# Two-block transformer forward pass with streamed, split-precision weight chunks

A Trainium2 kernel in Tile, and a series of changes to it. Each change is traced through the code, then its result is given.

The kernel streams 313 weight chunks of 128 by 1024 by DMA into eight `raw` slots and splits each into a high part `whi` on ACT and a low part `wlo` on DVE. `take` hands out 128-column pieces, eight to a chunk, and `mm3` adds three matmuls per product into a PSUM bank. When a bank is complete its evict function runs on DVE, ACT or both. The evicts that end a stage update the residual `h[m]` and call `nxt.block(m)`, which prepares the split input (except for the last norm) and the sums of squares of the next norm. Temporaries come from the pool `tp` with one to three slots per tag. `tc.manual_schedule()` keeps each engine's instructions in code order, and Tile adds the waits for data and for slots.

## The inputs

The reference program's inputs, by name, type and shape:

~~~text
x: float32 [1, 256, 1024]
p: float32 [2, 1, 256, 256]
norm_mix: float32 [2, 1024]
norm_ffn: float32 [2, 1024]
norm_ple: float32 [2, 1024]
norm_final: float32 [1024]
da_w_qkv: float32 [1, 1024, 3072]
da_w_o: float32 [1, 1024, 1024]
da_lambda_q1: float32 [1, 64]
da_lambda_k1: float32 [1, 64]
da_lambda_q2: float32 [1, 64]
da_lambda_k2: float32 [1, 64]
da_subln: float32 [1, 128]
na_w_qkv: float32 [1, 1024, 3072]
na_b_qkv: float32 [1, 3072]
na_rpb: float32 [1, 16, 15, 31]
na_w_o: float32 [1, 1024, 1024]
ffn_w_gate: float32 [2, 1024, 2816]
ffn_w_up: float32 [2, 1024, 2816]
ffn_w_down: float32 [2, 2816, 1024]
ple_w_proj: float32 [2, 256, 1024]
ple_w_gate: float32 [2, 1024, 1024]
meta_tokens_2: float32 [16, 1024]
norm_mix_g_2: float32 [1, 1024]
w_in_2: float32 [1, 1024, 3080]
b_f_2: float32 [1, 8]
conv_w_2: float32 [1, 3, 512]
out_norm_g_2: float32 [1, 1024]
w_out_2: float32 [1, 1024, 1024]
norm_mlp_g_2: float32 [1, 1024]
w_ff1_2: float32 [1, 1024, 4096]
w_ff2_2: float32 [1, 4096, 1024]
final_norm_g_2: float32 [1024]
~~~

## The kernel

This version passes the check below. Parts that the changes do not touch are left out, as marked.

~~~python
from contextlib import ExitStack
import concourse.bass as bass
import concourse.tile as tile
from concourse import mybir
from concourse._compat import with_exitstack
F32 = mybir.dt.float32
F32R = mybir.dt.float32r
AF = mybir.ActivationFunctionType
ALU = mybir.AluOpType
AX = mybir.AxisListType
PSUM = bass.MemoryType.PSUM
D = 1024
T = 256
NK = 8
FH = 2816
NFB = FH // 128
NMETA = 16
L2 = T + NMETA
NHALF = 313
RAWB = 8
HB = 6
LA = HB - 2
VEC = {}
def _vec_layout():
    o = 0
    for name, n in (
        ("nmix0", 8), ("nmix1", 8), ("nffn0", 8), ("nffn1", 8), ("nple0", 8), ("nple1", 8),
        ("nfin", 8), ("nmix2", 8), ("nmlp2", 8), ("nfin2", 8), ("subln", 1), ("bq", 8), ("bk", 8),
        ("ong", 8), ("cw", 12), ("bf", 1), ("lam", 4),
    ):
        VEC[name] = (o, n)
        o += n
    return o
NVEC = _vec_layout()
C_ID, C_DIST, C_MASK, C_IND, NCST = 0, 128, 640, 1184, 1186
class WeightStream:
    def __init__(self, nc, W, rawp, hp):
        self.nc, self.W, self.rawp, self.hp = nc, W, rawp, hp
        self.plan = []
        self.raw, self.parts = {}, {}
        self.ndma = self.nconv = 0
    def load_to(self, n):
        while self.ndma < min(n, NHALF):
            j = self.ndma
            t = self.rawp.tile([128, 1024], F32, tag="raw", name=f"raw{j}")
            self.nc.sync.dma_start(out=t, in_=self.W[j])
            self.raw[j] = t
            self.ndma += 1
    def conv_to(self, n):
        nc = self.nc
        while self.nconv < min(n, NHALF):
            j = self.nconv
            self.load_to(j + 1)
            raw = self.raw.pop(j)
            hi = self.hp.tile([128, 1024], F32R, tag="whi", name=f"whi{j}")
            lo = self.hp.tile([128, 1024], F32R, tag="wlo", name=f"wlo{j}")
            nc.scalar.copy(out=hi, in_=raw)
            nc.vector.tensor_tensor(out=lo, in0=raw, in1=hi.bitcast(F32), op=ALU.subtract)
            self.parts[j] = (hi, lo)
            self.nconv += 1
            self.load_to(self.nconv + RAWB)
    def take(self, src, n=1):
        i = len(self.plan)
        j, s = divmod(i, 8)
        assert s + n <= 8
        for q in range(n):
            name, layer, r, c = src
            self.plan.append((name, layer, r, c + 128 * q))
        self.conv_to(j + 1 + LA)
        for old in [q for q in self.parts if q < j]:
            del self.parts[old]
        hi, lo = self.parts[j]
        return hi[:, 128 * s:128 * (s + n)], lo[:, 128 * s:128 * (s + n)]
@with_exitstack
def tile_two_block_transformer(
# ... lines 76 to 86 left out
):
    nc = tc.nc
    pe, act, dve, pool = nc.tensor, nc.scalar, nc.vector, nc.gpsimd
    rawp = ctx.enter_context(tc.tile_pool(name="rawp", bufs=RAWB))
    hp = ctx.enter_context(tc.tile_pool(name="hp", bufs=HB))
    cp = ctx.enter_context(tc.tile_pool(name="cp", bufs=1))
    xp = ctx.enter_context(tc.tile_pool(name="xp", bufs=2))
    tp = ctx.enter_context(tc.tile_pool(name="tp", bufs=3))
    mmp = ctx.enter_context(tc.tile_pool(name="mmp", bufs=5, space=PSUM))
    axp = ctx.enter_context(tc.tile_pool(name="axp", bufs=3, space=PSUM))
    ws = WeightStream(nc, W, rawp, hp)
    def mm_bank(name="mm"):
        return mmp.tile([128, 512], F32, tag="mm", name=name)
    def aux_bank(name="aux"):
        return axp.tile([128, 512], F32, tag="aux", name=name)
    def tmp(tag, n=T, dt=F32, bufs=None):
        return tp.tile([128, n], dt, tag=tag, name=tag, **({"bufs": bufs} if bufs else {}))
    ctx.enter_context(tc.manual_schedule())
    pin = cp.tile([128, 2, 2, T], F32, name="pin")
    nc.sync.dma_start(out=pin[:, 0], in_=pT[0])
    ws.load_to(2)
    vec = cp.tile([128, NVEC], F32, name="vec")
    nc.sync.dma_start(out=vec, in_=vecs)
    h = [cp.tile([128, T], F32, name=f"h{k}") for k in range(NK)]
    for k in range(NK):
        nc.sync.dma_start(out=h[k], in_=xT[k])
    cs = cp.tile([128, C_DIST], F32, name="cs")
    nc.sync.dma_start(out=cs, in_=cst[:, :C_DIST])
    ws.load_to(5)
    ind = cp.tile([128, 2], F32, name="ind")
    nc.sync.dma_start(out=ind, in_=cst[:, C_IND:C_IND + 2])
    nc.sync.dma_start(out=pin[:, 1], in_=pT[1])
    meta = cp.tile([128, NK, NMETA], F32, name="meta")
    nc.sync.dma_start(out=meta, in_=metaT)
    ws.load_to(RAWB)
    ident = cs[:, C_ID:C_ID + 128]
    ones = cp.tile([128, 128], F32, name="ones")
    dve.memset(ones, 1.0)
    onesn = cp.tile([128, 2], F32, name="onesn")
    dve.memset(onesn, 1.0 / D)
    mhalf = cp.tile([128, 8], F32, name="mhalf")
    pool.memset(mhalf, -0.5)
    def V(name, k=0):
        o, n = VEC[name]
        return vec[:, o + k:o + k + 1]
    def mm3(ps, w, x, start, stop):
        wh, wl = w
        xh, xl = x
        pe.matmul(out=ps, lhsT=wh, rhs=xh, start=start, stop=False)
        pe.matmul(out=ps, lhsT=wl, rhs=xh, start=False, stop=False)
        pe.matmul(out=ps, lhsT=wh, rhs=xl, start=False, stop=stop)
    def gemm_steps(nk, cols, src, rhs, evict, first=4, n=T):
        nm = len(cols)
        groups = [list(range(min(first, nm)))] + [[m] for m in range(first, nm)]
        for g in groups:
            banks = {m: mm_bank(f"mm{m}") for m in g}
            for k in range(nk):
                for m in g:
                    def step(k=k, m=m, banks=banks):
                        name, layer, c = src(cols[m])
                        mm3(banks[m][:, :n], ws.take((name, layer, 128 * k, c)), rhs(k),
                            k == 0, k == nk - 1)
                        if k == nk - 1:
                            evict(m, banks[m])
                    yield step
    def run(steps, hooks=None):
        for i, s in enumerate(steps):
            s()
            if hooks and i in hooks:
                hooks[i]()
    class Norm:
        def __init__(self, g, eps, last=False):
            self.g, self.eps = g, eps
            self.acc = tmp("acc", bufs=2)
            self.x = {}
            self.last = last
        def block(self, k):
            if not self.last:
                self.x[k] = split_scaled(h[k], V(self.g, k), f"x{k}")
            self.sumsq(k)
        def sumsq(self, k):
            if k == 0:
                act.activation(out=self.acc, in_=h[k], func=AF.Square)
            else:
                sq = tmp("sq", bufs=2)
                act.activation(out=sq, in_=h[k], func=AF.Square)
                dve.tensor_tensor(out=self.acc, in0=self.acc, in1=sq, op=ALU.add)
        def col(self):
            self.r = col_rstd(self.acc, self.eps)
            self.dg = diag(self.r)
        def bcast(self):
            ps = bcast_mm(self.dg)
            self.rb = cp.tile([128, T], F32, tag="rb", name="rb", bufs=2)
            act.copy(out=self.rb, in_=ps[:, :T])
            return ps
        def rhs(self, k):
            return self.x[k]
    def split_scaled(src, gcol, tag, n=T):
        xh = xp.tile([128, L2], F32R, tag=f"h{tag}", name=f"h{tag}")
        xl = xp.tile([128, L2], F32R, tag=f"l{tag}", name=f"l{tag}")
        split_into(xh[:, :n], xl[:, :n], src, gcol)
        return xh[:, :n], xl[:, :n]
    def split_into(xh, xl, src, gcol):
        act.activation(out=xh, in_=src, func=AF.Copy, scale=gcol)
        dve.scalar_tensor_tensor(out=xl, in0=src, scalar=gcol, in1=xh.bitcast(F32),
                                 op0=ALU.mult, op1=ALU.subtract)
    def col_ms(acc):
        ps = aux_bank("colps")
        for tb in range(2):
            pe.matmul(out=ps[:, 2 * tb:2 * tb + 2], lhsT=acc[:, 128 * tb:128 * tb + 128],
                      rhs=onesn, start=True, stop=True)
        return ps[:, 0:4:2]
    def rpow(m, n=2, tag="rc"):
        r = cp.tile([128, 8], F32, tag=tag, name=tag, bufs=4)
        pool.tensor_tensor(out=r[:, :n], in0=m[:, :n], in1=mhalf[:, :n], op=ALU.pow)
        return r
    def col_rstd(acc, eps):
        ms = col_ms(acc)
        m = cp.tile([128, 8], F32, tag="mc", name="mc", bufs=4)
        dve.tensor_scalar(out=m[:, :2], in0=ms, scalar1=eps, scalar2=None, op0=ALU.add)
        return rpow(m)
    def diag(r):
        dg = tmp("dg", bufs=2)
        for tb in range(2):
            dve.tensor_scalar(out=dg[:, 128 * tb:128 * tb + 128], in0=ident,
                              scalar1=r[:, tb:tb + 1], scalar2=None, op0=ALU.mult)
        return dg
    def bcast_mm(dg):
        ps = aux_bank("bps")
        for tb in range(2):
            s = slice(128 * tb, 128 * tb + 128)
            pe.matmul(out=ps[:, s], lhsT=ones, rhs=dg[:, s], start=True, stop=True)
        return ps
    def transpose(out, in_):
        k = in_.shape[0]
        pe.transpose(out=out, in_=in_, identity=ident[:k, :k])
    proj = [cp.tile([128, T], F32, name=f"proj{k}") for k in range(NK)]
    def ple_proj(i):
        ph = tp.tile([128, 2, T], F32R, tag="ph", name="ph", bufs=1)
        pl = tp.tile([128, 2, T], F32R, tag="pl", name="pl", bufs=1)
        act.copy(out=ph, in_=pin[:, i])
        dve.tensor_tensor(out=pl, in0=pin[:, i], in1=ph.bitcast(F32), op=ALU.subtract)
        def evict(m, ps):
            act.copy(out=proj[m], in_=ps[:, :T])
        run(gemm_steps(2, range(8), lambda c: ("ple_w_proj", i, 128 * c),
                       lambda k: (ph[:, k], pl[:, k]), evict, first=1))
    def ffn(i, nm, nxt):
        with ExitStack() as es:
            fp = es.enter_context(tc.tile_pool(name=f"ffn{i}", bufs=1))
# ... lines 236 to 238 left out
            def evict(m, ps):
                w, b = order[m]
                if w == "ffn_w_gate":
                    g1 = tmp("t1")
                    dve.tensor_tensor(out=g1, in0=ps[:, :T], in1=nm.rb, op=ALU.mult)
                    s = tmp("t2")
                    act.activation(out=s, in_=g1, func=AF.Silu)
                    st[b] = s
                else:
                    hd = tmp("t3")
                    dve.tensor_tensor(out=hd, in0=ps[:, :T], in1=st.pop(b), op=ALU.mult)
                    hh = fp.tile([128, T], F32R, name=f"hh{b}")
                    hl = fp.tile([128, T], F32R, name=f"hl{b}")
                    act.copy(out=hh, in_=hd)
                    dve.tensor_tensor(out=hl, in0=hd, in1=hh.bitcast(F32), op=ALU.subtract)
                    hid[b] = (hh, hl)
            run(gemm_steps(NK, order, lambda c: (c[0], i, 128 * c[1]), nm.rhs, evict),
                {9: nm.col, 19: nm.bcast})
            def evict2(m, ps):
                t = tmp("t1")
                dve.tensor_tensor(out=t, in0=ps[:, :T], in1=nm.rb, op=ALU.mult)
                dve.tensor_tensor(out=h[m], in0=h[m], in1=t, op=ALU.add)
                nxt.block(m)
            run(gemm_steps(NFB, range(NK), lambda c: ("ffn_w_down", i, 128 * c),
                           lambda k: hid[k], evict2))
    def ple(i, nm, nxt):
        def evict(m, ps):
            g1 = tmp("t1")
            dve.tensor_tensor(out=g1, in0=ps[:, :T], in1=nm.rb, op=ALU.mult)
            s = tmp("t2")
            act.activation(out=s, in_=g1, func=AF.Sigmoid)
            t = tmp("t3")
            dve.tensor_tensor(out=t, in0=s, in1=proj[m], op=ALU.mult)
            dve.tensor_tensor(out=h[m], in0=h[m], in1=t, op=ALU.add)
            nxt.block(m)
        run(gemm_steps(NK, range(NK), lambda c: ("ple_w_gate", i, 128 * c), nm.rhs, evict),
            {9: nm.col, 19: nm.bcast})
    def out_proj(name, layer, parts, nxt):
        def evict(m, ps):
            dve.tensor_tensor(out=h[m], in0=ps[:, :T], in1=h[m], op=ALU.add)
            nxt.block(m)
        return gemm_steps(NK, range(NK), lambda c: (name, layer, 128 * c),
                          lambda k: parts[k], evict)
    def take_n(it, n):
        for _ in range(n):
            s = next(it, None)
            if s is None:
                return
            s()
    def v_natural(name, nm, evict):
        banks = [[mm_bank(f"v{tb}{n}") for n in range(2)] for tb in range(2)]
        for k in range(NK):
            xh, xl = nm.rhs(k)
            for n in range(2):
                wh, wl = ws.take((name, 0, 128 * k, 2 * D + 512 * n), 4)
                for tb in range(2):
                    s = slice(128 * tb, 128 * tb + 128)
                    ps = banks[tb][n]
                    pe.matmul(out=ps, lhsT=xh[:, s], rhs=wh, start=(k == 0), stop=False)
                    pe.matmul(out=ps, lhsT=xh[:, s], rhs=wl, start=False, stop=False)
                    pe.matmul(out=ps, lhsT=xl[:, s], rhs=wh, start=False, stop=(k == NK - 1))
            if k == 2:
                nm.col()
# ... lines 302 to 306 left out
    def diff_attention(nm, nxt):
        with ExitStack() as es:
            ap = es.enter_context(tc.tile_pool(name="da", bufs=3))
            dist = ap.tile([128, 2, T], F32, name="dist", bufs=1)
# ... lines 311 to 313 left out
            lp = ap.tile([128, 2], F32, name="lp", bufs=1)
# ... lines 315 to 317 left out
            le = ap.tile([128, 2], F32, name="le", bufs=1)
            act.activation(out=le, in_=lps[:, :2], func=AF.Exp)
            lam = ap.tile([128, 1], F32, name="lam", bufs=1)
# ... lines 321 to 323 left out
            sub8 = ap.tile([128, 1], F32, name="sub8", bufs=1)
            dve.tensor_scalar(out=sub8, in0=V("subln"), scalar1=1.0 - lam_init, scalar2=None,
                              op0=ALU.mult)
            vt = [ap.tile([128, D], F32, name=f"v{tb}", bufs=1) for tb in range(2)]
            def evict_v(tb, n, ps):
                act.activation(out=vt[tb][:, 512 * n:512 * n + 512], in_=ps, func=AF.Copy,
                               scale=nm.r[:, tb:tb + 1])
            v_natural("da_w_qkv", nm, evict_v)
            rb8 = ap.tile([128, T], F32, name="rb8", bufs=1)
            act.mul(out=rb8, in_=nm.rb, mul=-0.125)
            S = {}
            def project(i):
                qt = ap.tile([128, T], F32, tag="q", name="q")
                kt = ap.tile([128, T], F32, tag="k", name="k")
                def evict(m, ps):
                    dve.tensor_tensor(out=(qt, kt)[m], in0=ps[:, :T], in1=(rb8, nm.rb)[m],
                                      op=ALU.mult)
                run(gemm_steps(NK, range(2), lambda c: ("da_w_qkv", 0, D * c + 128 * i), nm.rhs,
                               evict, first=1))
                S[i] = dict(q=qt, k=kt)
            def scores(i):
                s = S[i]
                bt = ap.tile([128, 2, T], F32, tag="bt", name="bt", bufs=2)
                act.mul(out=bt, in_=dist, mul=2.0 ** -(i + 1))
                mn = ap.tile([128, 4], F32, tag="mn", name="mn")
                sm = ap.tile([128, 4], F32, tag="sm", name="sm")
# ... lines 350 to 356 left out
                for qb in range(2):
                    e = ap.tile([128, 2, T], F32, tag="e", name="e", bufs=4)
# ... lines 359 to 368 left out
            def combine(i):
                s = S[i]
                rc = ap.tile([128, 4], F32, tag="rcp", name="rcp")
                dve.reciprocal(out=rc, in_=s["sm"])
                c1 = ap.tile([128, 2], F32, tag="c1", name="c1")
                dve.tensor_scalar(out=c1, in0=rc[:, 1:4:2], scalar1=lam, scalar2=None, op0=ALU.mult)
                s["a"] = []
                for qb in range(2):
                    e = s["e"][qb]
                    act.activation(out=e[:, 1], in_=e[:, 1], func=AF.Copy, scale=c1[:, qb:qb + 1])
                    a = ap.tile([128, T], F32, tag="a", name="a", bufs=4)
# ... lines 380 to 382 left out
            def trans(i):
                s = S[i]
                ps = aux_bank("T")
                for qb in range(2):
                    for kb in range(2):
                        transpose(ps[:, kb * T + 128 * qb:kb * T + 128 * qb + 128],
                                  s["a"][qb][:, 128 * kb:128 * kb + 128])
                aT = ap.tile([128, 2, T], F32, tag="aT", name="aT", bufs=2)
                act.copy(out=aT, in_=ps.rearrange("p (a b) -> p a b", a=2))
                s["aT"] = aT
            def av(i):
# ... lines 394 to 401 left out
                ss = ap.tile([128, 2], F32, tag="ss", name="ss")
# ... lines 403 to 407 left out
                m = ap.tile([128, 2], F32, tag="ms", name="ms")
# ... lines 409 to 411 left out
                on = ap.tile([128, T], F32, tag="on", name="on", bufs=2)
# ... lines 413 to 418 left out
            def outT_(i):
                s = S.pop(i)
                ps = aux_bank("oT")
                for qb in range(2):
                    sl = slice(128 * qb, 128 * qb + 128)
                    transpose(ps[:, sl], s["on"][:, sl])
                o[i] = split_scaled(ps[:, :T], sub8, f"x{i}")
            wo = out_proj("da_w_o", 0, o, nxt)
            H = 8
# ... lines 428 to 443 left out
    def nbr_attention(nm, nxt):
        with ExitStack() as es:
            ap = es.enter_context(tc.tile_pool(name="na", bufs=3))
            vt = [ap.tile([128, D], F32, name=f"v{tb}", bufs=1) for tb in range(2)]
            bv = ap.tile([128, D], F32, name="bv", bufs=1)
            nc.sync.dma_start(out=bv, in_=bvb)
            bias = {}
            def load_bias(hd):
                b = ap.tile([128, 2, T], F32, tag="nb", name="nb", bufs=4)
                nc.sync.dma_start(out=b, in_=nab[hd])
                bias[hd] = b
            for hd in range(2):
                load_bias(hd)
            bq8 = ap.tile([128, NK], F32, name="bq8", bufs=1)
# ... lines 458 to 460 left out
            def evict_v(tb, n, ps):
                sl = slice(512 * n, 512 * n + 512)
                dve.scalar_tensor_tensor(out=vt[tb][:, sl], in0=ps, scalar=nm.r[:, tb:tb + 1],
                                         in1=bv[:, sl], op0=ALU.mult, op1=ALU.add)
            v_natural("na_w_qkv", nm, evict_v)
            S = {}
            def project(j):
                qt = ap.tile([128, T], F32, tag="q", name="q")
                kt = ap.tile([128, T], F32, tag="k", name="k")
                def evict(m, ps):
                    t = tmp("t1")
                    dve.tensor_tensor(out=t, in0=ps[:, :T], in1=nm.rb, op=ALU.mult)
                    if m == 0:
                        act.activation(out=qt, in_=t, func=AF.Identity, scale=0.125,
                                       bias=bq8[:, j:j + 1])
                    else:
                        act.activation(out=kt, in_=t, func=AF.Identity, bias=V("bk", j))
# ... lines 478 to 483 left out
            def scores(j):
                s = S[j]
                mx = ap.tile([128, 4], F32, tag="mn", name="mx")
                nx = ap.tile([128, 4], F32, tag="nx", name="nx")
                sm = ap.tile([128, 4], F32, tag="sm", name="sm")
                rc = ap.tile([128, 4], F32, tag="rcp", name="rcp")
                for hh in range(2):
                    b = bias.pop(2 * j + hh)
                    ps = aux_bank("sc")
                    e = ap.tile([128, 2, T], F32, tag="e", name="e", bufs=4)
# ... lines 494 to 512 left out
            def combine(j):
                s = S[j]
                dve.reciprocal(out=s["rc"], in_=s["sm"])
                for hh in range(2):
                    e = s["e"][hh]
                    for qb in range(2):
                        c = 2 * hh + qb
                        dve.tensor_scalar(out=e[:, qb], in0=e[:, qb], scalar1=s["rc"][:, c:c + 1],
                                          scalar2=None, op0=ALU.mult)
            def trans(j):
                s = S[j]
                s["aT"] = {}
                for hh in range(2):
                    ps = aux_bank("T")
                    for qb in range(2):
                        for kb in range(2):
                            transpose(ps[:, kb * T + 128 * qb:kb * T + 128 * qb + 128],
                                      s["e"][hh][:, qb, 128 * kb:128 * kb + 128])
                    aT = ap.tile([128, 2, T], F32, tag="aT", name="aT", bufs=4)
                    act.copy(out=aT, in_=ps.rearrange("p (a b) -> p a b", a=2))
                    s["aT"][hh] = aT
            o = {}
            def av(j):
# ... lines 536 to 542 left out
                xh = xp.tile([128, L2], F32R, tag=f"hx{j}", name=f"hx{j}")
                xl = xp.tile([128, L2], F32R, tag=f"lx{j}", name=f"lx{j}")
                act.copy(out=xh[:, :T], in_=ps[:, :T])
                dve.tensor_tensor(out=xl[:, :T], in0=ps[:, :T], in1=xh[:, :T].bitcast(F32),
                                  op=ALU.subtract)
                o[j] = (xh[:, :T], xl[:, :T])
            wo = out_proj("na_w_o", 0, o, nxt)
            H = 8
            for i in range(H + 2):
                if i < H:
                    project(i)
                else:
                    take_n(wo, (12, 12)[i - H])
                if 0 <= i - 2 < H:
# ... lines 557 to 564 left out
    class Norm2(Norm):
        def __init__(self):
            super().__init__("nfin", 1e-6)
            self.acc2 = tmp("acc2", bufs=1)
            self.gg = cp.tile([128, NK], F32, name="gg")
            o1, o2 = VEC["nfin"][0], VEC["nmix2"][0]
            dve.tensor_tensor(out=self.gg, in0=vec[:, o1:o1 + NK], in1=vec[:, o2:o2 + NK],
                              op=ALU.mult)
            for k in range(NK):
                xh = xp.tile([128, L2], F32R, tag=f"hx{k}", name=f"hx{k}")
                xl = xp.tile([128, L2], F32R, tag=f"lx{k}", name=f"lx{k}")
                split_into(xh[:, :NMETA], xl[:, :NMETA], meta[:, k], V("nmix2", k))
                self.x[k] = (xh, xl)
            accm = tmp("accm", 128, bufs=1)
            dve.memset(accm, 0.0)
            mq = tmp("mq", 128, bufs=1)
            act.activation(out=mq, in_=meta.rearrange("p k t -> p (k t)"), func=AF.Square)
            dve.tensor_reduce(out=accm[:, :NMETA], in_=mq.rearrange("p (k t) -> p t k", k=NK),
                              axis=AX.X, op=ALU.add)
            ps = aux_bank("colm")
            pe.matmul(out=ps[:, :2], lhsT=accm, rhs=onesn, start=True, stop=True)
            m = cp.tile([128, 8], F32, tag="mc", name="mcm", bufs=4)
            dve.tensor_scalar(out=m[:, :1], in0=ps[:, 0:1], scalar1=1e-5, scalar2=None, op0=ALU.add)
            r = rpow(m, 1)
            dg = tmp("dg", bufs=2)
            dve.tensor_scalar(out=dg[:, :128], in0=ident, scalar1=r[:, 0:1], scalar2=None,
                              op0=ALU.mult)
            ps = aux_bank("bm")
            pe.matmul(out=ps[:, :128], lhsT=ones, rhs=dg[:, :128], start=True, stop=True)
            self.R = cp.tile([128, L2], F32, name="R")
            act.copy(out=self.R[:, :NMETA], in_=ps[:, :NMETA])
        def block(self, k):
            xh, xl = self.x[k]
            split_into(xh[:, NMETA:], xl[:, NMETA:], h[k], self.gg[:, k:k + 1])
            self.sumsq(k)
            sq = self.acc2 if k == 0 else tmp("sq", bufs=2)
            act.activation(out=sq, in_=h[k], func=AF.Square, scale=V("nfin", k))
            if k:
                dve.tensor_tensor(out=self.acc2, in0=self.acc2, in1=sq, op=ALU.add)
        def col(self):
            self.r = col_rstd(self.acc, self.eps)
            ms2 = col_ms(self.acc2)
            m = cp.tile([128, 8], F32, tag="mc", name="mc2", bufs=4)
            dve.tensor_tensor(out=m[:, :2], in0=ms2, in1=self.r[:, :2], op=ALU.mult)
            dve.tensor_tensor(out=m[:, :2], in0=m[:, :2], in1=self.r[:, :2], op=ALU.mult)
            dve.tensor_scalar(out=m[:, :2], in0=m[:, :2], scalar1=1e-5, scalar2=None, op0=ALU.add)
            r2 = rpow(m)
            dve.tensor_tensor(out=r2[:, :2], in0=r2[:, :2], in1=self.r[:, :2], op=ALU.mult)
            self.dg = diag(r2)
            self.dg1 = diag(self.r)
        def bcast(self):
            ps = bcast_mm(self.dg)
            act.copy(out=self.R[:, NMETA:], in_=ps[:, :T])
            ps = bcast_mm(self.dg1)
            self.rb = cp.tile([128, T], F32, tag="rb", name="rb1", bufs=2)
            act.copy(out=self.rb, in_=ps[:, :T])
    def mixer2(nm, nxt):
        with ExitStack() as es:
            ap = es.enter_context(tc.tile_pool(name="fa", bufs=2))
            mask = ap.tile([128, 2, L2], F32, name="mask", bufs=1)
            nc.sync.dma_start(out=mask, in_=cst[:, C_MASK:C_MASK + 2 * L2].rearrange(
                "p (a b) -> p a b", a=2))
            R8 = ap.tile([128, T], F32, name="R8", bufs=1)
            R2 = ap.tile([128, L2], F32, name="R2", bufs=1)
            cum = ap.tile([32, L2], F32, name="cum", bufs=1)
            cumq = ap.tile([128, 2, 8], F32, name="cumq", bufs=1)
            S = {j: {} for j in range(4)}
            o = {}
            QK = {"k": 512, "q": 0, "v": 1024, "f": 1536, "b": 1544, "c": 2056, "u": 2568}
            def after_bcast():
                nm.bcast()
                act.mul(out=R8, in_=nm.R[:, NMETA:], mul=-0.125)
                act.activation(out=R2, in_=nm.R, func=AF.Square)
            def gate(ps):
                def t(nm_):
                    return ap.tile([32, L2], F32, tag=nm_, name=nm_, bufs=1)
                z, e, w, w2, acc = t("fz"), t("fe"), t("fw"), t("fw2"), t("facc")
                dve.tensor_tensor(out=z, in0=ps[:32, :L2], in1=nm.R[:32], op=ALU.mult)
                dve.tensor_scalar(out=z, in0=z, scalar1=V("bf")[:32], scalar2=None, op0=ALU.add)
                dve.tensor_scalar(out=e, in0=z, scalar1=-1.0, scalar2=None, op0=ALU.mult)
                dve.tensor_tensor(out=e, in0=e, in1=z, op=ALU.min)
                act.activation(out=e, in_=e, func=AF.Exp)
                dve.tensor_scalar(out=w, in0=e, scalar1=2.0, scalar2=None, op0=ALU.add)
                dve.reciprocal(out=w, in_=w)
                dve.tensor_tensor(out=w, in0=w, in1=e, op=ALU.mult)
                dve.tensor_tensor(out=w2, in0=w, in1=w, op=ALU.mult)
                dve.tensor_scalar(out=acc, in0=w2, scalar1=1.0 / 15, scalar2=1.0 / 13,
                                  op0=ALU.mult, op1=ALU.add)
                for c in (11, 9, 7, 5, 3, 1):
                    dve.tensor_tensor(out=acc, in0=acc, in1=w2, op=ALU.mult)
                    dve.tensor_scalar(out=acc, in0=acc, scalar1=1.0 / c, scalar2=None, op0=ALU.add)
                dve.scalar_tensor_tensor(out=acc, in0=acc, scalar=2.0, in1=w, op0=ALU.mult,
                                         op1=ALU.mult)
                dve.scalar_tensor_tensor(out=acc, in0=z, scalar=0.0, in1=acc, op0=ALU.min,
                                         op1=ALU.subtract)
                dve.memset(w, 1.0)
                dve.tensor_tensor_scan(out=cum, data0=w, data1=acc, initial=0.0, op0=ALU.mult,
                                       op1=ALU.add)
            def cum_cols():
                ps = aux_bank("cq")
                for qb in range(2):
                    c0 = NMETA + 128 * qb
                    pe.transpose(out=ps[:, 32 * qb:32 * qb + 32], in_=cum[:, c0:c0 + 128],
                                 identity=ident[:32, :32])
                dve.tensor_copy(out=cumq, in_=ps[:, :64].rearrange("p (a b) -> p a b", a=2)[:, :, :8])
            def evict_qkv(what, j, ps):
# ... lines 671 to 673 left out
                elif what == "k":
                    s["k"] = ap.tile([128, L2], F32, tag="k", name="k")
                    dve.tensor_tensor(out=s["k"], in0=ps[:, :L2], in1=nm.R, op=ALU.mult)
                elif what == "q":
                    s["q"] = ap.tile([128, T], F32, tag="q", name="q")
                    dve.tensor_tensor(out=s["q"], in0=ps[:, NMETA:L2], in1=R8, op=ALU.mult)
                else:
                    s["vT"] = ap.tile([128, L2], F32, tag="vT", name="vT")
                    dve.tensor_tensor(out=s["vT"], in0=ps[:, :L2], in1=nm.R, op=ALU.mult)
            def rhs_all(k):
                xh, xl = nm.x[k]
                return xh, xl
            def src(c):
                what, j = c
                return ("w_in_2", 0, (QK[what] + 128 * j) if what != "f" else -1)
            def project(items, first, hooks=None):
                run(gemm_steps(NK, items, src, rhs_all,
                               lambda m, ps: evict_qkv(items[m][0], items[m][1], ps),
                               first=first, n=L2), hooks)
            def v_trans(j):
                s = S[j]
                ps = aux_bank("vt")
                for i, (a, b) in enumerate(((16, 144), (144, 272), (0, 16))):
                    pe.transpose(out=ps[:b - a, 128 * i:128 * i + 128], in_=s["vT"][:, a:b],
                                 identity=ident)
                v = ap.tile([128, 3, 128], F32, tag="v", name="v")
                act.copy(out=v[:, :2], in_=ps[:, :256].rearrange("p (a b) -> p a b", a=2))
                act.copy(out=v[:16, 2], in_=ps[:16, 256:384])
                s["v"] = v
            def scores(j):
                s = S[j]
                mn = ap.tile([128, 4], F32, tag="mn", name="mn")
                s["sm"] = ap.tile([128, 4], F32, tag="sm", name="sm")
                s["e"] = {}
                for hh in range(2):
# ... lines 709 to 720 left out
                    for qb in range(2):
# ... lines 722 to 724 left out
                        dk = ap.tile([128, L2], F32, tag="dk", name="dk", bufs=3)
# ... lines 726 to 728 left out
                        e = ap.tile([128, L2], F32, tag="e", name="e", bufs=6)
# ... lines 730 to 735 left out
            def trans(j):
# ... lines 737 to 739 left out
                for hh in range(2):
# ... lines 741 to 747 left out
                    aT = ap.tile([128, 384], F32, tag="aT", name="aT", bufs=3)
                    act.copy(out=aT, in_=ps[:, :384])
                    s["aT"][hh] = aT
                am = ap.tile([16, 512], F32, tag="am", name="am", bufs=1)
                act.copy(out=am, in_=pm[:16])
                s["am"] = am
            def av(j):
# ... lines 755 to 770 left out
                rs = ap.tile([128, 4, 1], F32, tag="rs", name="rs")
                dve.reciprocal(out=rs[:, :, 0], in_=s["sm"])
                on = ap.tile([128, 4, 64], F32, tag="on", name="on")
# ... lines 774 to 777 left out
                ss = ap.tile([128, 4], F32, tag="ss", name="ss")
# ... lines 779 to 782 left out
                r = ap.tile([128, 4, 1], F32, tag="rr", name="rr")
# ... lines 784 to 786 left out
            def out_trans(j):
                on = S[j]["on"].rearrange("p a b -> p (a b)")
                ps = aux_bank("oT")
                for qb in range(2):
                    sl = slice(128 * qb, 128 * qb + 128)
                    transpose(ps[:, sl], on[:, sl])
                o[j] = split_scaled(ps[:, :T], V("ong", j), f"x{j}")
            C = {}
            def evict_conv(what, j, ps):
                if what == "c":
                    C["cu"] = ap.tile([128, L2], F32, tag="cu", name="cu")
                    dve.tensor_tensor(out=C["cu"], in0=ps[:, :L2], in1=R2, op=ALU.mult)
                elif what == "u":
                    cu = C["cu"]
                    dve.tensor_tensor(out=cu, in0=ps[:, :L2], in1=cu, op=ALU.mult)
                    y = ap.tile([128, T], F32, tag="y", name="y")
# ... lines 803 to 816 left out
            def conv(j, mid=None):
                items = [("c", j), ("u", j), ("b", j)]
                run(gemm_steps(NK, items, src, rhs_all,
                               lambda m, ps: evict_conv(items[m][0], j, ps), first=1, n=L2), mid)
            def conv_norm(j):
# ... lines 822 to 826 left out
                m = ap.tile([128, 4], F32, tag="cm", name="cm")
                dve.tensor_scalar(out=m, in0=ps[:, :4], scalar1=1e-5, scalar2=None, op0=ALU.add)
                r = ap.tile([128, 4, 1], F32, tag="cr", name="cr")
                pool.tensor_tensor(out=r[:, :, 0], in0=m, in1=mhalf[:, :4], op=ALU.pow)
                re = ap.tile([128, 4, 64], F32, tag="cre", name="cre")
                dve.tensor_copy(out=re, in_=r.to_broadcast([128, 4, 64]))
                C["re", j] = re
            def conv_out(j):
                y, _ = C.pop(j)
                re = C.pop(("re", j)).rearrange("p a b -> p (a b)")
                ps = aux_bank("cT")
                for tb in range(2):
                    sl = slice(128 * tb, 128 * tb + 128)
                    transpose(ps[:, sl], re[:, sl])
                dve.tensor_tensor(out=y, in0=y, in1=ps[:, :T], op=ALU.mult)
                o[4 + j] = split_scaled(y, V("ong", 4 + j), f"x{4 + j}")
            project([("f", 0), ("k", 0), ("q", 0), ("v", 0)], 4, {9: nm.col, 21: after_bcast})
            for k in range(NK):
                dve.scalar_tensor_tensor(out=h[k], in0=h[k], scalar=V("nfin", k), in1=nm.rb,
                                         op0=ALU.mult, op1=ALU.mult)
            project([("k", 1), ("q", 1), ("v", 1)], 1, {7: lambda: v_trans(0)})
            cum_cols()
            scores(0)
            project([("k", 2), ("q", 2), ("v", 2)], 1, {7: lambda: v_trans(1)})
            trans(0)
            scores(1)
            av(0)
            project([("k", 3), ("q", 3), ("v", 3)], 1, {7: lambda: v_trans(2)})
            out_trans(0)
            trans(1)
            scores(2)
            av(1)
            conv(0, {7: lambda: v_trans(3)})
            out_trans(1)
            trans(2)
            scores(3)
            av(2)
            conv(1, {7: lambda: conv_norm(0), 15: lambda: conv_out(0)})
            out_trans(2)
            trans(3)
            conv(2, {1: lambda: av(3), 7: lambda: conv_norm(1), 11: lambda: out_trans(3),
                     15: lambda: conv_out(1)})
            conv(3, {7: lambda: conv_norm(2), 15: lambda: conv_out(2)})
            wo = out_proj("w_out_2", 0, o, nxt)
            take_n(wo, 6)
# ... lines 872 to 875 left out
    def ff2(nm, nxt):
        with ExitStack() as es:
            fp = es.enter_context(tc.tile_pool(name="ff", bufs=1))
            r2b = fp.tile([128, T], F32, name="r2b")
            hid = {}
            def bc():
                ps = nm.bcast()
                act.activation(out=r2b, in_=ps[:, :T], func=AF.Square)
            for half in range(2):
                def evict(m, ps):
                    rl = tmp("t2")
                    act.activation(out=rl, in_=ps[:, :T], func=AF.Relu)
                    sq = tmp("t1")
                    dve.tensor_tensor(out=sq, in0=rl, in1=rl, op=ALU.mult)
                    hh = fp.tile([128, T], F32R, tag=f"hh{m}", name=f"hh{m}")
                    hl = fp.tile([128, T], F32R, tag=f"hl{m}", name=f"hl{m}")
                    act.copy(out=hh, in_=sq)
                    dve.tensor_tensor(out=hl, in0=sq, in1=hh.bitcast(F32), op=ALU.subtract)
                    hid[m] = (hh, hl)
                run(gemm_steps(NK, range(16), lambda c: ("w_ff1_2", 0, 2048 * half + 128 * c),
                               nm.rhs, evict), None if half else {9: nm.col, 19: bc})
                def evict2(m, ps):
                    t = tmp("t1")
                    dve.tensor_tensor(out=t, in0=ps[:, :T], in1=r2b, op=ALU.mult)
                    dve.tensor_tensor(out=h[m], in0=h[m], in1=t, op=ALU.add)
                    if half:
                        nxt.block(m)
                run(gemm_steps2(16, half, hid, evict2))
    def gemm_steps2(nk, half, hid, evict):
        groups = [list(range(4))] + [[m] for m in range(4, NK)]
        for g in groups:
            banks = {m: mm_bank(f"mm{m}") for m in g}
            for k in range(nk):
                for m in g:
                    def step(k=k, m=m, banks=banks):
                        mm3(banks[m][:, :T], ws.take(("w_ff2_2", 0, 2048 * half + 128 * k, 128 * m)),
                            hid[k], k == 0, k == nk - 1)
                        if k == nk - 1:
                            evict(m, banks[m])
                    yield step
    ple_proj(0)
    n = Norm("nmix0", 1e-6)
    for k in range(NK):
        n.block(k)
    nf = Norm("nffn0", 1e-6)
    diff_attention(n, nf)
    npl = Norm("nple0", 1e-6)
    ffn(0, nf, npl)
    n = Norm("nmix1", 1e-6)
    ple(0, npl, n)
    nf = Norm("nffn1", 1e-6)
# ... lines 927 to 930 left out
    n2 = Norm2()
    ple(1, npl, n2)
    nm = Norm("nmlp2", 1e-5)
    mixer2(n2, nm)
    fin = Norm("nfin2", 1e-5, last=True)
    ff2(nm, fin)
    fin.col()
    fin.bcast()
    for k in range(NK):
        y = tmp("t1")
        dve.scalar_tensor_tensor(out=y, in0=h[k], scalar=V("nfin2", k), in1=fin.rb, op0=ALU.mult,
                                 op1=ALU.mult)
        nc.sync.dma_start(out=outT[k], in_=y)
    assert len(ws.plan) == 8 * NHALF, len(ws.plan)
    return ws.plan
def _consts(np):
    c = np.zeros((128, NCST), np.float32)
# ... lines 948 to 950 left out
    for qb in range(2):
        c[:, C_DIST + T * qb:C_DIST + T * qb + T] = np.abs(128 * qb + p - kk)
        key = np.arange(L2)[None, :]
        c[:, C_MASK + L2 * qb:C_MASK + L2 * qb + L2] = np.where(
            key <= NMETA + 128 * qb + p, 0.0, 1e30)
    c[:64, C_IND] = 1.0 / 64
    c[64:, C_IND + 1] = 1.0 / 64
    return c
def _layout(inp, np):
    f = {k: np.asarray(v) for k, v in inp.items()}
    def cols(a):
        return a.reshape(-1, 128).T
    vec = np.zeros((128, NVEC), np.float32)
    def put(name, a):
        o, n = VEC[name]
        vec[:a.shape[0], o:o + n] = a
# ... lines 967 to 993 left out
    p = f["p"][:, 0].transpose(0, 2, 1).reshape(2, 2, 128, T).transpose(0, 2, 1, 3)
    meta = f["meta_tokens_2"].T.reshape(NK, 128, NMETA).transpose(1, 0, 2)
    bvb = np.broadcast_to(f["na_b_qkv"][0, 2 * D:][None], (128, D))
    return dict(xT=x, pT=p, metaT=meta, vecs=vec, bvb=bvb, nab=nab, cst=_consts(np))
# ... lines 998 to 1010 left out
def kernel(**inputs):
# ... lines 1012 to 1017 left out
    args = [nc.dram_tensor(f"in_{k}", s, F32, kind="ExternalInput").ap() for k, s in shapes]
    args.append(nc.dram_tensor("out_0", (NK, 128, T), F32, kind="ExternalOutput").ap())
# ... lines 1020 to 1027 left out
~~~

## The check

Each version is built for the chip and then run in the instruction-level simulator with its race detector on. The run must end, and the outputs must be finite and agree with the reference within bounds. A version can fail by a data race (a PSUM bank conflict among them), a semaphore race, a deadlock, NaN or inf, wrong values, a read of memory that it has not written, or a refusal by the build. The simulator fills memory that was never written with NaN and refuses most reads of bytes that still belong to an earlier tile. Tile gives a tile its slot at its first write; tiles of one tag take their slots in the order in which the code first writes them, while other ready work may be reordered; a deadlock over slots is found when the kernel is built.

## Change 1, to the kernel above

~~~diff
--- before.py
+++ after.py
@@ -18,7 +18,7 @@
 L2 = T + NMETA
 NHALF = 313
 RAWB = 8
-HB = 6
+HB = 5
 LA = HB - 2
 VEC = {}
 def _vec_layout():
@@ -38,7 +38,8 @@
         self.nc, self.W, self.rawp, self.hp = nc, W, rawp, hp
         self.plan = []
         self.raw, self.parts = {}, {}
-        self.ndma = self.nconv = 0
+        self.ndma = self.nconv = self.nhi = 0
+        self.later = []
     def load_to(self, n):
         while self.ndma < min(n, NHALF):
             j = self.ndma
@@ -48,17 +49,29 @@
             self.ndma += 1
     def conv_to(self, n):
         nc = self.nc
-        while self.nconv < min(n, NHALF):
-            j = self.nconv
-            self.load_to(j + 1)
+        for j in range(self.nconv, min(n, NHALF)):
+            self.hi_to(j + 2)
             raw = self.raw.pop(j)
-            hi = self.hp.tile([128, 1024], F32R, tag="whi", name=f"whi{j}")
+            hi = self.parts[j]
             lo = self.hp.tile([128, 1024], F32R, tag="wlo", name=f"wlo{j}")
-            nc.scalar.copy(out=hi, in_=raw)
             nc.vector.tensor_tensor(out=lo, in0=raw, in1=hi.bitcast(F32), op=ALU.subtract)
             self.parts[j] = (hi, lo)
             self.nconv += 1
             self.load_to(self.nconv + RAWB)
+    def hi_to(self, n):
+        for j in range(self.nhi, min(n, NHALF)):
+            self.load_to(j + 1)
+            hi = self.hp.tile([128, 1024], F32R, tag="whi", name=f"whi{j}", bufs=HB + 1)
+            self.nc.scalar.copy(out=hi, in_=self.raw[j])
+            self.parts[j] = hi
+            self.nhi += 1
+    def defer(self, fn):
+        while len(self.later) > 3:
+            self.later.pop(0)()
+        self.later.append(fn)
+    def flush(self):
+        while self.later:
+            self.later.pop(0)()
     def take(self, src, n=1):
         i = len(self.plan)
         j, s = divmod(i, 8)
@@ -66,7 +79,9 @@
         for q in range(n):
             name, layer, r, c = src
             self.plan.append((name, layer, r, c + 128 * q))
-        self.conv_to(j + 1 + LA)
+        if s == 0:
+            self.conv_to(j + 1 + LA)
+            self.flush()
         for old in [q for q in self.parts if q < j]:
             del self.parts[old]
         hi, lo = self.parts[j]
@@ -162,7 +177,7 @@
             self.last = last
         def block(self, k):
             if not self.last:
-                self.x[k] = split_scaled(h[k], V(self.g, k), f"x{k}")
+                self.x[k] = split_scaled(h[k], V(self.g, k), f"x{k}", later=True)
             self.sumsq(k)
         def sumsq(self, k):
             if k == 0:
@@ -170,8 +185,10 @@
             else:
                 sq = tmp("sq", bufs=2)
                 act.activation(out=sq, in_=h[k], func=AF.Square)
-                dve.tensor_tensor(out=self.acc, in0=self.acc, in1=sq, op=ALU.add)
+                ws.defer(lambda: dve.tensor_tensor(
+                    out=self.acc, in0=self.acc, in1=sq, op=ALU.add))
         def col(self):
+            ws.flush()
             self.r = col_rstd(self.acc, self.eps)
             self.dg = diag(self.r)
         def bcast(self):
@@ -181,15 +198,20 @@
             return ps
         def rhs(self, k):
             return self.x[k]
-    def split_scaled(src, gcol, tag, n=T):
+    def split_scaled(src, gcol, tag, n=T, later=False):
         xh = xp.tile([128, L2], F32R, tag=f"h{tag}", name=f"h{tag}")
         xl = xp.tile([128, L2], F32R, tag=f"l{tag}", name=f"l{tag}")
-        split_into(xh[:, :n], xl[:, :n], src, gcol)
+        split_into(xh[:, :n], xl[:, :n], src, gcol, later)
         return xh[:, :n], xl[:, :n]
-    def split_into(xh, xl, src, gcol):
+    def split_into(xh, xl, src, gcol, later=False):
         act.activation(out=xh, in_=src, func=AF.Copy, scale=gcol)
-        dve.scalar_tensor_tensor(out=xl, in0=src, scalar=gcol, in1=xh.bitcast(F32),
-                                 op0=ALU.mult, op1=ALU.subtract)
+        def lo():
+            dve.scalar_tensor_tensor(out=xl, in0=src, scalar=gcol, in1=xh.bitcast(F32),
+                                     op0=ALU.mult, op1=ALU.subtract)
+        if later:
+            ws.defer(lo)
+        else:
+            lo()
     def col_ms(acc):
         ps = aux_bank("colps")
         for tb in range(2):
@@ -250,7 +272,8 @@
                     hh = fp.tile([128, T], F32R, name=f"hh{b}")
                     hl = fp.tile([128, T], F32R, name=f"hl{b}")
                     act.copy(out=hh, in_=hd)
-                    dve.tensor_tensor(out=hl, in0=hd, in1=hh.bitcast(F32), op=ALU.subtract)
+                    ws.defer(lambda: dve.tensor_tensor(
+                        out=hl, in0=hd, in1=hh.bitcast(F32), op=ALU.subtract))
                     hid[b] = (hh, hl)
             run(gemm_steps(NK, order, lambda c: (c[0], i, 128 * c[1]), nm.rhs, evict),
                 {9: nm.col, 19: nm.bcast})
@@ -595,13 +618,15 @@
             act.copy(out=self.R[:, :NMETA], in_=ps[:, :NMETA])
         def block(self, k):
             xh, xl = self.x[k]
-            split_into(xh[:, NMETA:], xl[:, NMETA:], h[k], self.gg[:, k:k + 1])
+            split_into(xh[:, NMETA:], xl[:, NMETA:], h[k], self.gg[:, k:k + 1], later=True)
             self.sumsq(k)
             sq = self.acc2 if k == 0 else tmp("sq", bufs=2)
             act.activation(out=sq, in_=h[k], func=AF.Square, scale=V("nfin", k))
             if k:
-                dve.tensor_tensor(out=self.acc2, in0=self.acc2, in1=sq, op=ALU.add)
+                ws.defer(lambda: dve.tensor_tensor(
+                    out=self.acc2, in0=self.acc2, in1=sq, op=ALU.add))
         def col(self):
+            ws.flush()
             self.r = col_rstd(self.acc, self.eps)
             ms2 = col_ms(self.acc2)
             m = cp.tile([128, 8], F32, tag="mc", name="mc2", bufs=4)
@@ -890,7 +915,8 @@
                     hh = fp.tile([128, T], F32R, tag=f"hh{m}", name=f"hh{m}")
                     hl = fp.tile([128, T], F32R, tag=f"hl{m}", name=f"hl{m}")
                     act.copy(out=hh, in_=sq)
-                    dve.tensor_tensor(out=hl, in0=sq, in1=hh.bitcast(F32), op=ALU.subtract)
+                    ws.defer(lambda: dve.tensor_tensor(
+                        out=hl, in0=sq, in1=hh.bitcast(F32), op=ALU.subtract))
                     hid[m] = (hh, hl)
                 run(gemm_steps(NK, range(16), lambda c: ("w_ff1_2", 0, 2048 * half + 128 * c),
                                nm.rhs, evict), None if half else {9: nm.col, 19: bc})
@@ -917,6 +943,7 @@
     n = Norm("nmix0", 1e-6)
     for k in range(NK):
         n.block(k)
+        ws.flush()
     nf = Norm("nffn0", 1e-6)
     diff_attention(n, nf)
     npl = Norm("nple0", 1e-6)
@@ -934,6 +961,7 @@
     mixer2(n2, nm)
     fin = Norm("nfin2", 1e-5, last=True)
     ff2(nm, fin)
+    ws.flush()
     fin.col()
     fin.bcast()
     for k in range(NK):
~~~

The change converts `whi` one chunk ahead of `wlo`, cuts `HB` to 5, and queues low-half subtracts and norm adds in `ws.later`, which drains past three entries or at chunk starts. Two things are to be checked: whether the `t1` slots in `ff2` can be freed before their next writes in DVE order, and whether the `sq` slots in `Norm2.block` can be freed without ACT and DVE waiting on each other.

Tag `t1` has three slots. In `ff2` the evicts of `m` 0 to 3 fall in the last four takes of one chunk, with no flush between them. The fourth `sq = tmp("t1")` is written on DVE while three `hl` subtracts sit in `ws.later`, and `> 3` has popped none. DVE would wait for a subtract behind its own write. That is a fault, but `ple(1, npl, n2)` runs earlier.

There blocks 0 to 3 also share a chunk, and `sq` has two slots. Block 1 fills both; the queue then holds lo 0, lo 1, the `acc` add and the `acc2` add. Block 2's three `defer` calls pop lo 0, lo 1 and that `acc` add, which frees one slot for the Square in `sumsq`. The Square with `scale=V("nfin", k)` needs the other, held until block 1's `acc2` add.

Block 3's first `defer` pops that add, behind DVE's `dve.tensor_tensor(out=t, in0=s, in1=proj[m], op=ALU.mult)`. Its `s` comes from a Sigmoid behind the stalled Square on ACT. The circle is closed.

Verdict: it deadlocks.

Result: the version deadlocked.

~~~text
DeadlockException: Deadlock detected!
Tile raw223_8679 (needed by I-8680, InstDMACopy from kernel.py::47) is waiting for a slot of tag 'raw' of pool 'rawp' (bufs=8); all of that tag's slots are held by raw215_8281, raw216_8313, raw217_8357, raw218_8397, raw219_8491, raw220_8521, raw221_8561, raw222_8596.
Tile sq_8653 (needed by I-8654, InstActivation from kernel.py::624) is waiting for a slot of tag 'sq' (without tag= or offset=, a tile's tag is its name) of pool 'tp' (bufs=2); all of that tag's slots are held by sq_8636, sq_8650.
If the tiles on a line above must be live at the same time, raise bufs= for their tag or give some of them another tag.
  line 1048, in kernel: with tile.TileContext(nc) as tc:
~~~

## Change 2, to the kernel above

This one passes the check and is taken as given; a later change starts from it.

~~~diff
--- before.py
+++ after.py
@@ -59,6 +59,20 @@
             self.parts[j] = (hi, lo)
             self.nconv += 1
             self.load_to(self.nconv + RAWB)
+    def hi_to(self, n):
+        for j in range(self.nhi, min(n, NHALF)):
+            self.load_to(j + 1)
+            hi = self.hp.tile([128, 1024], F32R, tag="whi", name=f"whi{j}", bufs=HB + 1)
+            self.nc.scalar.copy(out=hi, in_=self.raw[j])
+            self.parts[j] = hi
+            self.nhi += 1
+    def defer(self, fn):
+        while len(self.later) > 3:
+            self.later.pop(0)()
+        self.later.append(fn)
+    def flush(self):
+        while self.later:
+            self.later.pop(0)()
     def take(self, src, n=1):
         i = len(self.plan)
         j, s = divmod(i, 8)
~~~

## Change 3, on top of change 2

~~~diff
--- before.py
+++ after.py
@@ -18,7 +18,7 @@
 L2 = T + NMETA
 NHALF = 313
 RAWB = 8
-HB = 6
+HB = 5
 LA = HB - 2
 VEC = {}
 def _vec_layout():
@@ -38,7 +38,8 @@
         self.nc, self.W, self.rawp, self.hp = nc, W, rawp, hp
         self.plan = []
         self.raw, self.parts = {}, {}
-        self.ndma = self.nconv = 0
+        self.ndma = self.nconv = self.nhi = 0
+        self.later = []
     def load_to(self, n):
         while self.ndma < min(n, NHALF):
             j = self.ndma
@@ -48,13 +49,11 @@
             self.ndma += 1
     def conv_to(self, n):
         nc = self.nc
-        while self.nconv < min(n, NHALF):
-            j = self.nconv
-            self.load_to(j + 1)
+        for j in range(self.nconv, min(n, NHALF)):
+            self.hi_to(j + 2)
             raw = self.raw.pop(j)
-            hi = self.hp.tile([128, 1024], F32R, tag="whi", name=f"whi{j}")
+            hi = self.parts[j]
             lo = self.hp.tile([128, 1024], F32R, tag="wlo", name=f"wlo{j}")
-            nc.scalar.copy(out=hi, in_=raw)
             nc.vector.tensor_tensor(out=lo, in0=raw, in1=hi.bitcast(F32), op=ALU.subtract)
             self.parts[j] = (hi, lo)
             self.nconv += 1
@@ -66,8 +65,8 @@
             self.nc.scalar.copy(out=hi, in_=self.raw[j])
             self.parts[j] = hi
             self.nhi += 1
-    def defer(self, fn):
-        while len(self.later) > 3:
+    def defer(self, fn, keep=3):
+        while len(self.later) > keep:
             self.later.pop(0)()
         self.later.append(fn)
     def flush(self):
@@ -80,7 +79,9 @@
         for q in range(n):
             name, layer, r, c = src
             self.plan.append((name, layer, r, c + 128 * q))
-        self.conv_to(j + 1 + LA)
+        if s == 0:
+            self.conv_to(j + 1 + LA)
+            self.flush()
         for old in [q for q in self.parts if q < j]:
             del self.parts[old]
         hi, lo = self.parts[j]
@@ -195,15 +196,20 @@
             return ps
         def rhs(self, k):
             return self.x[k]
-    def split_scaled(src, gcol, tag, n=T):
+    def split_scaled(src, gcol, tag, n=T, later=False):
         xh = xp.tile([128, L2], F32R, tag=f"h{tag}", name=f"h{tag}")
         xl = xp.tile([128, L2], F32R, tag=f"l{tag}", name=f"l{tag}")
-        split_into(xh[:, :n], xl[:, :n], src, gcol)
+        split_into(xh[:, :n], xl[:, :n], src, gcol, later)
         return xh[:, :n], xl[:, :n]
-    def split_into(xh, xl, src, gcol):
+    def split_into(xh, xl, src, gcol, later=False):
         act.activation(out=xh, in_=src, func=AF.Copy, scale=gcol)
-        dve.scalar_tensor_tensor(out=xl, in0=src, scalar=gcol, in1=xh.bitcast(F32),
-                                 op0=ALU.mult, op1=ALU.subtract)
+        def lo():
+            dve.scalar_tensor_tensor(out=xl, in0=src, scalar=gcol, in1=xh.bitcast(F32),
+                                     op0=ALU.mult, op1=ALU.subtract)
+        if later:
+            ws.defer(lo)
+        else:
+            lo()
     def col_ms(acc):
         ps = aux_bank("colps")
         for tb in range(2):
@@ -264,7 +270,8 @@
                     hh = fp.tile([128, T], F32R, name=f"hh{b}")
                     hl = fp.tile([128, T], F32R, name=f"hl{b}")
                     act.copy(out=hh, in_=hd)
-                    dve.tensor_tensor(out=hl, in0=hd, in1=hh.bitcast(F32), op=ALU.subtract)
+                    ws.defer(lambda: dve.tensor_tensor(
+                        out=hl, in0=hd, in1=hh.bitcast(F32), op=ALU.subtract))
                     hid[b] = (hh, hl)
             run(gemm_steps(NK, order, lambda c: (c[0], i, 128 * c[1]), nm.rhs, evict),
                 {9: nm.col, 19: nm.bcast})
@@ -609,13 +616,15 @@
             act.copy(out=self.R[:, :NMETA], in_=ps[:, :NMETA])
         def block(self, k):
             xh, xl = self.x[k]
-            split_into(xh[:, NMETA:], xl[:, NMETA:], h[k], self.gg[:, k:k + 1])
+            split_into(xh[:, NMETA:], xl[:, NMETA:], h[k], self.gg[:, k:k + 1], later=True)
             self.sumsq(k)
-            sq = self.acc2 if k == 0 else tmp("sq", bufs=2)
+            sq = self.acc2 if k == 0 else tmp("sq2", bufs=2)
             act.activation(out=sq, in_=h[k], func=AF.Square, scale=V("nfin", k))
             if k:
-                dve.tensor_tensor(out=self.acc2, in0=self.acc2, in1=sq, op=ALU.add)
+                ws.defer(lambda: dve.tensor_tensor(
+                    out=self.acc2, in0=self.acc2, in1=sq, op=ALU.add))
         def col(self):
+            ws.flush()
             self.r = col_rstd(self.acc, self.eps)
             ms2 = col_ms(self.acc2)
             m = cp.tile([128, 8], F32, tag="mc", name="mc2", bufs=4)
@@ -904,7 +913,8 @@
                     hh = fp.tile([128, T], F32R, tag=f"hh{m}", name=f"hh{m}")
                     hl = fp.tile([128, T], F32R, tag=f"hl{m}", name=f"hl{m}")
                     act.copy(out=hh, in_=sq)
-                    dve.tensor_tensor(out=hl, in0=sq, in1=hh.bitcast(F32), op=ALU.subtract)
+                    ws.defer(lambda: dve.tensor_tensor(
+                        out=hl, in0=sq, in1=hh.bitcast(F32), op=ALU.subtract), 1)
                     hid[m] = (hh, hl)
                 run(gemm_steps(NK, range(16), lambda c: ("w_ff1_2", 0, 2048 * half + 128 * c),
                                nm.rhs, evict), None if half else {9: nm.col, 19: bc})
@@ -931,6 +941,7 @@
     n = Norm("nmix0", 1e-6)
     for k in range(NK):
         n.block(k)
+        ws.flush()
     nf = Norm("nffn0", 1e-6)
     diff_attention(n, nf)
     npl = Norm("nple0", 1e-6)
@@ -948,6 +959,7 @@
     mixer2(n2, nm)
     fin = Norm("nfin2", 1e-5, last=True)
     ff2(nm, fin)
+    ws.flush()
     fin.col()
     fin.bcast()
     for k in range(NK):
~~~

The change converts `whi` one chunk ahead, cuts `HB` to 5, and queues several low-half subtracts and the `acc2` adds through `ws.defer`, with a `keep` of 1 in `ff2`. Two things are to be checked: whether each `t1` slot in `ff2` can be freed before its next write in DVE order, and whether the `sq2` slots can be freed without ACT and DVE waiting on each other.

`ff2` passes `keep` 1, and `while len(self.later) > keep` runs before the append, so at most two subtracts stay queued. Evicts 0 to 3 share a chunk: the third call issues `hl` 0, and only then is the fourth `sq = tmp("t1")` written. With three slots, that write takes the slot `hl` 0 has read earlier in DVE order. Later evicts come one per chunk, each after a flush, and `evict2` reads its `t1` at once. In `ffn`, `st.pop(b)` needs the gate's evict first, so at most two of the first four evicts hold a `t3` slot for a queued subtract.

In `Norm2.block` the `acc` add is issued directly; the lo subtract and the `acc2` add are queued. When block 3's Square needs the first `sq2` slot, the queue holds add 1, lo 2, add 2 and lo 3. The next code line is the `defer` of add 3, which pops add 1, so nothing between them can wait on that Square.

The chunk slots hold as well. Chunk `j`'s take writes `whi` `j + 4` into six slots and `wlo` `j + 3` into five, both over chunk `j - 2`, whose matmuls are all issued.

Verdict: it passes the check.

Result: the version passed the check.

## Change 4, on top of change 3

~~~diff
--- before.py
+++ after.py
@@ -65,8 +65,8 @@
             self.nc.scalar.copy(out=hi, in_=self.raw[j])
             self.parts[j] = hi
             self.nhi += 1
-    def defer(self, fn, keep=3):
-        while len(self.later) > keep:
+    def defer(self, fn):
+        while len(self.later) > 3:
             self.later.pop(0)()
         self.later.append(fn)
     def flush(self):
@@ -177,7 +177,7 @@
             self.last = last
         def block(self, k):
             if not self.last:
-                self.x[k] = split_scaled(h[k], V(self.g, k), f"x{k}")
+                self.x[k] = split_scaled(h[k], V(self.g, k), f"x{k}", later=True)
             self.sumsq(k)
         def sumsq(self, k):
             if k == 0:
@@ -185,8 +185,10 @@
             else:
                 sq = tmp("sq", bufs=2)
                 act.activation(out=sq, in_=h[k], func=AF.Square)
-                dve.tensor_tensor(out=self.acc, in0=self.acc, in1=sq, op=ALU.add)
+                ws.defer(lambda: dve.tensor_tensor(
+                    out=self.acc, in0=self.acc, in1=sq, op=ALU.add))
         def col(self):
+            ws.flush()
             self.r = col_rstd(self.acc, self.eps)
             self.dg = diag(self.r)
         def bcast(self):
@@ -914,7 +916,7 @@
                     hl = fp.tile([128, T], F32R, tag=f"hl{m}", name=f"hl{m}")
                     act.copy(out=hh, in_=sq)
                     ws.defer(lambda: dve.tensor_tensor(
-                        out=hl, in0=sq, in1=hh.bitcast(F32), op=ALU.subtract), 1)
+                        out=hl, in0=sq, in1=hh.bitcast(F32), op=ALU.subtract))
                     hid[m] = (hh, hl)
                 run(gemm_steps(NK, range(16), lambda c: ("w_ff1_2", 0, 2048 * half + 128 * c),
                                nm.rhs, evict), None if half else {9: nm.col, 19: bc})
~~~

The change postpones the low-half subtracts and `acc` adds of `Norm` through `ws.defer`, adds a `flush` to `Norm.col`, and fixes the queue threshold at 3 for every caller. Two things are to be checked: whether the `sq` slots written in `sumsq` can be freed without ACT and DVE waiting on each other, and whether each `t1` slot in `ff2` can be freed before its next write in DVE order.

`sumsq` fills one of two `sq` slots on ACT, so Square 3 needs the slot that add 1 reads. In a `Norm` other than `fin`, lo 2, add 2 and lo 3 are queued behind add 1 by then. There the `defer` directly after Square 3 sees at least four entries and pops add 1, with no DVE work between them that could wait on ACT. The initial blocks flush one by one. `Norm2` queues three entries per block from block 1 on, so add 1 is popped in block 2. These slots are freed.

`t1` has three slots. In `ff2` steps 28 to 31 evict `m` 0 to 3 at `s` 4 to 7, and the flush at step 24 left the queue empty. Each evict writes `sq = tmp("t1")` on DVE and then queues the `hl` subtract that reads it. The first three calls find 0, 1 and 2 entries and pop nothing.

The fourth write needs a slot while `hl` 0, 1 and 2 are all in `ws.later`; they are issued by the flush of step 32. The Trainium skill's "PSUM — Partial Sum Buffer" calls VectorE's queue strict FIFO, so DVE waits for its own later subtract.

Verdict: it deadlocks.

Result: the version deadlocked.

~~~text
DeadlockException: Deadlock detected!
Tile raw264_10705 (needed by I-10706, InstDMACopy from kernel.py::47) is waiting for a slot of tag 'raw' of pool 'rawp' (bufs=8); all of that tag's slots are held by raw256_10371, raw257_10412, raw258_10451, raw259_10490, raw260_10538, raw261_10570, raw262_10610, raw263_10646.
Tile t1_10695 (needed by I-10696, InstTensorTensor from kernel.py::914) is waiting for a slot of tag 't1' (without tag= or offset=, a tile's tag is its name) of pool 'tp' (bufs=3); all of that tag's slots are held by t1_10665, t1_10675, t1_10685.
If the tiles on a line above must be live at the same time, raise bufs= for their tag or give some of them another tag.
  line 1048, in kernel: with tile.TileContext(nc) as tc:
~~~

## Change 5, on top of change 3

~~~diff
--- before.py
+++ after.py
@@ -177,7 +177,7 @@
             self.last = last
         def block(self, k):
             if not self.last:
-                self.x[k] = split_scaled(h[k], V(self.g, k), f"x{k}")
+                self.x[k] = split_scaled(h[k], V(self.g, k), f"x{k}", later=True)
             self.sumsq(k)
         def sumsq(self, k):
             if k == 0:
@@ -185,8 +185,10 @@
             else:
                 sq = tmp("sq", bufs=2)
                 act.activation(out=sq, in_=h[k], func=AF.Square)
-                dve.tensor_tensor(out=self.acc, in0=self.acc, in1=sq, op=ALU.add)
+                ws.defer(lambda: dve.tensor_tensor(
+                    out=self.acc, in0=self.acc, in1=sq, op=ALU.add))
         def col(self):
+            ws.flush()
             self.r = col_rstd(self.acc, self.eps)
             self.dg = diag(self.r)
         def bcast(self):
@@ -941,7 +943,6 @@
     n = Norm("nmix0", 1e-6)
     for k in range(NK):
         n.block(k)
-        ws.flush()
     nf = Norm("nffn0", 1e-6)
     diff_attention(n, nf)
     npl = Norm("nple0", 1e-6)
@@ -959,7 +960,6 @@
     mixer2(n2, nm)
     fin = Norm("nfin2", 1e-5, last=True)
     ff2(nm, fin)
-    ws.flush()
     fin.col()
     fin.bcast()
     for k in range(NK):
~~~

The change postpones the low-half subtracts and `acc` adds of `Norm` through `ws.defer`, flushes in `Norm.col`, and drops the flushes after each initial `n.block` and before `fin.col`. Two things are to be checked: whether the two `sq` slots can be freed in order across the eight initial blocks, and whether the adds queued for `fin` are issued without ACT and DVE waiting on each other.

Each initial block after block 0 queues a lo and an add, and `defer` pops down to three before it appends. When block 3's Square needs the first `sq` slot, the queue is add 1, lo 2, add 2, lo 3. The `defer` directly after it pops add 1. Blocks 4 to 7 repeat this with adds 2 to 5, so ACT ends with no open wait. Lo 6, add 6, lo 7 and add 7 remain, and the first take of `v_natural`, at `s == 0`, flushes them before its matmuls.

`fin` has `last=True` and queues adds only. At block 3 in `ff2` the third `sq` Square waits for add 1, and its `defer` finds two entries and pops none. Next comes the take of step 64, with `conv_to` and then `flush`. The DVE subtract in `conv_to` reads a `whi` that ACT copied at the previous chunk's start, ahead of the Square, so DVE reaches add 1 and the slot is freed. Blocks 4 to 7 have a flush between them. Add 7 is issued by the `ws.flush()` that opens `col`, before `col_rstd` reads `acc`. In `Norm2`, block 2's three `defer` calls pop lo 0, lo 1 and `acc` add 1 before block 3 needs that slot.

Verdict: it passes the check.

Result: the version passed the check.

## Change 6, on top of change 3

~~~diff
--- before.py
+++ after.py
@@ -177,7 +177,7 @@
             self.last = last
         def block(self, k):
             if not self.last:
-                self.x[k] = split_scaled(h[k], V(self.g, k), f"x{k}")
+                self.x[k] = split_scaled(h[k], V(self.g, k), f"x{k}", later=True)
             self.sumsq(k)
         def sumsq(self, k):
             if k == 0:
@@ -185,8 +185,10 @@
             else:
                 sq = tmp("sq", bufs=2)
                 act.activation(out=sq, in_=h[k], func=AF.Square)
-                dve.tensor_tensor(out=self.acc, in0=self.acc, in1=sq, op=ALU.add)
+                ws.defer(lambda: dve.tensor_tensor(
+                    out=self.acc, in0=self.acc, in1=sq, op=ALU.add))
         def col(self):
+            ws.flush()
             self.r = col_rstd(self.acc, self.eps)
             self.dg = diag(self.r)
         def bcast(self):
@@ -207,7 +209,7 @@
             dve.scalar_tensor_tensor(out=xl, in0=src, scalar=gcol, in1=xh.bitcast(F32),
                                      op0=ALU.mult, op1=ALU.subtract)
         if later:
-            ws.defer(lo)
+            ws.later.append(lo)
         else:
             lo()
     def col_ms(acc):
~~~

The change postpones the `Norm` subtracts and `acc` adds, flushes in `Norm.col`, and has `split_into` append its subtract to `ws.later` directly, so besides `flush` only `defer` calls trim the queue. Two things are to be checked: whether the `sq` and `sq2` slots can be freed without ACT and DVE waiting on each other, and whether every queued `lo` is issued before a matmul reads its `xl`.

At its default `keep`, `defer` pops until three entries remain, so one call can pop two. In a `Norm`, block 3's Square meets the queue lo 1, add 1, lo 2, add 2, lo 3; the `defer` directly after it pops lo 1 and add 1, which frees the slot with no other DVE work between. In `Norm2`, block 2's calls pop lo 0, lo 1 and `acc` add 1, and block 3's first call pops `acc2` add 1, ahead of the third `sq2` Square. `fin` queues adds only: its third `sq` Square waits for the next chunk's flush, and the DVE subtract before that flush reads a `whi` copied one chunk earlier.

A queued lo writes the `xl` that the next stage reads as `rhs`. The eighth block of a stage runs at `s` 7, since stages use multiples of eight pieces, 64 in `ple` and 176 for `ffn_w_down`. The next stage's first take therefore has `s == 0`, and `flush` empties the whole list. `ws.take` is an argument of `mm3`, and `v_natural` calls it before its matmuls, so every lo precedes its reader.

Verdict: it passes the check.

Result: the version passed the check.
